# A change to a kernel

A Trainium2 kernel in raw Bass. Each change is traced through the code before it is run; then its result is given, and at the end why.

## The inputs

From the reference program:

~~~python
D_MODEL = 1024
BATCH = 1
SEQ = 2048
DEPTH = 1
D_MIX = D_MODEL
HEAD_DIM = 64
W_A = D_MIX // 4
W_B = D_MIX // 4
W_C = D_MIX - W_A - W_B
N_HEADS_A = W_A // HEAD_DIM
N_Q_HEADS = W_C // HEAD_DIM
GQA_GROUP = 4
N_KV_HEADS = N_Q_HEADS // GQA_GROUP
KV_W = N_KV_HEADS * HEAD_DIM
CHUNK = 128
CONV_WIDTH = 31
CONV_PAD = CONV_WIDTH // 2
WINDOW = 128
BLOCK = 128
N_BUCKETS = 32
MAX_DISTANCE = 128
LN_EPS = 1e-5
NEG_INF = -1e30
DEEPNORM_ALPHA = (2 * DEPTH) ** 0.25
DEEPNORM_BETA = (8 * DEPTH) ** -0.25
SPLITS = (W_A, W_A, W_A,
          W_B, W_B, W_B,
          W_C, KV_W, KV_W, W_C)
D_IN = 3 * W_A + 3 * W_B + 2 * W_C + 2 * KV_W
ATTN_WIDTH = 3 * D_MODEL // 4
N_ATTN_HEADS = ATTN_WIDTH // HEAD_DIM
CONV_WIDTH_2 = D_MODEL - ATTN_WIDTH
MIX_WIDTH = ATTN_WIDTH + CONV_WIDTH_2
IN_WIDTH = 4 * ATTN_WIDTH + 4 * CONV_WIDTH_2
CONV_K = 3
DILATED_PATTERNS = ((128, 1), (512, 4), (2048, 16))
ROPE_THETA = 10000.0
NORM_EPS = 1e-6
_drawn_inputs = setup_inputs
def setup_inputs(seed=0):
    out = dict(first_inputs(seed))
    for name, value in second_inputs(seed + 1).items():
        if name != "x":
            out[name + "_2"] = value
    return out
def setup_inputs(seed=0):
    import zlib
    import numpy as np
    out = dict(_drawn_inputs(seed))
    spreads = {}
    factors = {'gmlp_ln_g': 7.308,
     'gmlp_ln_b': 8.0,
     'b_spatial': 3.601,
     'conv_b': 8.0,
     'conv_ln_g': 6.17,
     'conv_ln_b': 8.0,
     'attn_sink': 64.0,
     'rel_bias': 3.238,
     'norm_pre_g_2': 3.735,
     'norm_post_g_2': 46.444}
    for name, (base, spread) in spreads.items():
        noise = np.random.default_rng([zlib.crc32(name.encode()), seed]).standard_normal(out[name].shape)
        drawn = base * np.exp(spread * noise) if base else spread * noise
        out[name] = __import__('jax').numpy.asarray(drawn.astype(out[name].dtype))
    for name, factor in factors.items():
        out[name] = (out[name] * factor).astype(out[name].dtype)
    return out
~~~

## The kernel

This version passes the check below. Parts that the changes do not touch are left out, as marked.

~~~python
import concourse.bass as bass
from concourse import mybir
F32 = mybir.dt.float32
FR = mybir.dt.float32r
FH = mybir.dt.float16
BF = mybir.dt.bfloat16
ALU = mybir.AluOpType
ACT = mybir.ActivationFunctionType
S, D = 2048, 1024
NT = S // 128
NEG = -1e30
LN_EPS = 1e-5
RMS_EPS = 1e-6
DEEPNORM = 2 ** 0.25
PATTERNS = (1, 4, 16)
PSCALE = 1024.0
# ... lines 17 to 35 left out
    def wait(self, *after):
        for sem, n in flat(after):
            if self.seen.get(sem, 0) < n:
                self.seen[sem] = n
                self.eng.wait_ge(sem.h, n)
    def do(self, fn, *after, sem=None, by=1):
        self.wait(*after)
        ins = fn(self.eng)
        if sem is None:
            return None
        ins.then_inc(sem.h, by)
        return sem.bump(by)
class Ring:
    def __init__(self, bufs, sems=None):
        self.bufs, self.sems = bufs, sems
        self.free = [[] for _ in bufs]
        self.i = -1
    def take(self):
        self.i = (self.i + 1) % len(self.bufs)
        free, self.free[self.i] = self.free[self.i], []
        return self.i, self.bufs[self.i], free
def two_block_program(nc, A, out, ctx, stack):
    pe, act, dve, pool, sp = (Queue(e) for e in (nc.tensor, nc.scalar, nc.vector, nc.gpsimd, nc.sync))
    queues = (pe, act, dve, pool, sp)
    sems = []
# ... lines 61 to 66 left out
    def f(ap):
        return ap.bitcast(F32)
    p_tr, p_mm, p_s, p_pt, p_o = (sem("pe_" + n) for n in ("tr", "mm", "s", "pt", "o"))
    a_ev, a_hi, a_ex, a_pt = (sem("act_" + n) for n in ("ev", "hi", "ex", "pt"))
    d_st, d_ev, d_lo, d_mx, d_nm, d_pt, d_cv = (sem("dve_" + n) for n in ("st", "ev", "lo", "mx", "nm", "pt", "cv"))
    g_pw, g_w, g_el = (sem("pool_" + n) for n in ("pw", "w", "el"))
    m_const = sem("dma_const")
    slot_sems = {}
    def slots(name, n):
        if name not in slot_sems:
            slot_sems[name] = [sem(f"dma_{name}{i}") for i in range(n)]
        return slot_sems[name]
    marked = {}
    def phase_end():
        new = [(s, s.n) for s in sems if s.n > marked.get(s, 0)]
# ... lines 82 to 85 left out
    def sb(name, shape, dt=F32, scope=ctx):
        return scope.enter_context(nc.sbuf_tensor(name, shape, dt))
    banks = [ctx.enter_context(nc.psum_tensor(f"bank{i}", [128, 512], F32)) for i in range(8)]
    bank_free = [[] for _ in range(8)]
# ... lines 90 to 92 left out
        def take(self):
            self.i = (self.i + 1) % len(self.ids)
            b = self.ids[self.i]
            free, bank_free[b] = bank_free[b], []
            return b, banks[b], free
    def copy_hi(q):
        return (lambda e, o, i: e.activation(o, i, ACT.Copy)) if q is act else (lambda e, o, i: e.tensor_copy(o, i))
    ident = sb("ident", [128, 128])
    sink = sb("sink", [128, 8])
# ... lines 102 to 113 left out
    for dst, src in (
        (ident[:], A["c_ident"]),
        (sink[:], A["attn_sink"].partition_broadcast(128).rearrange("p a h -> p (a h)")),
        (gT[:], A["ln_in_g"].rearrange("(t p) -> p t", p=128)),
        (bT[:], A["ln_in_b"].rearrange("(t p) -> p t", p=128)),
        (g2T[:], A["norm_pre_g_2"].rearrange("(t p) -> p t", p=128)),
# ... lines 120 to 191 left out
        def __init__(self, tag, scope, w, n=2, width=256):
# ... lines 193 to 196 left out
        def load(self, cols, hi=None, lo=None):
            i, raw, free = self.raw.take()
            at = 0
            for c, n in cols:
                t = sp.do(lambda e, raw=raw, at=at, c=c, n=n: e.dma_start(raw[:, :, at:at + n], self.w[:, :, c:c + n]),
                          free, sem=self.raw.sems[i], by=16)
                at += n
            j = None
            hfree = []
            if hi is None:
                j, hb, hfree = self.hi.take()
                hi, lo = hb[:], self.lo[j][:]
            t_h = pool.do(lambda e, raw=raw, hi=hi: e.tensor_copy(hi, raw[:]), t, hfree, sem=g_w)
            t_l = pool.do(lambda e, raw=raw, hi=hi, lo=lo: e.tensor_tensor(lo, raw[:], f(hi), ALU.subtract), t_h, sem=g_w)
            self.raw.free[i] = [t_l]
            return j, hi, lo, t_l
# ... lines 213 to 221 left out
    class Dense:
        def __init__(self, weights, xh, xl, bk):
            self.w, self.xh, self.xl, self.bk, self.loaded = weights, xh, xl, bk, []
        def load(self, chunk):
            self.loaded.append((chunk, self.w.load(chunk[0])))
        def group(self, chunk, w, g, ready=None):
            (cols, kind, evacuate), (j, wh, wl, t_w) = chunk, w
            xh, xl = self.xh, self.xl
            pe.wait(t_w, ready)
            steps = {"f": ("f0", "f1"), "n": ("n0", "n1"), "fv": ("f0", "v")}[kind]
            for step in steps:
                b, bank, bfree = self.bk.take()
                pe.wait(bfree)
                if step[0] == "f":
                    u = int(step[1])
                    fs, ss = slice(128 * u, 128 * u + 128), slice(512 * g, 512 * g + 512)
                    t = products(bank[:], lambda k: (wh[:, k, fs], wl[:, k, fs]), lambda k: (xh[:, k, ss], xl[:, k, ss]), 8, p_mm)
                    i = 4 * u + g
                elif step[0] == "n":
                    i = 2 * g + int(step[1])
                    for u in range(2):
                        ss = slice(256 * i + 128 * u, 256 * i + 128 * u + 128)
                        t = products(bank[:, 256 * u:256 * u + 256], lambda k: (xh[:, k, ss], xl[:, k, ss]),
                                     lambda k: (wh[:, k, :], wl[:, k, :]), 8, p_mm)
                else:
                    i = 4 + g
                    for u in range(4):
                        ss = slice(512 * g + 128 * u, 512 * g + 128 * u + 128)
                        t = products(bank[:, 128 * u:128 * u + 128], lambda k: (xh[:, k, ss], xl[:, k, ss]),
                                     lambda k: (wh[:, k, 128:256], wl[:, k, 128:256]), 8, p_mm)
                bank_free[b] = flat_list(evacuate(bank, i, t))
                self.w.hi.free[j] = [t]
        def run(self, chunks, then=None):
# ... lines 255 to 257 left out
            for n, c in enumerate(chunks):
                if n + 1 < len(order):
                    self.load(order[n + 1])
                chunk, w = self.loaded.pop(0)
# ... lines 262 to 264 left out
        def run_with_norm(self, norm, first, then):
            for c in first:
                self.load(c)
            norm.scale(0)
            for g in range(4):
# ... lines 270 to 279 stand in the diff
        def __init__(self, tag, scope, n=3, t=2):
            self.f = Ring([sb(f"{tag}s{i}", [128, 512], scope=scope) for i in range(n)], slots("sf", 4))
            self.h = Ring([sb(f"{tag}sh{i}", [128, 512], FR, scope=scope) for i in range(2)], slots("sh", 2))
            self.l = Ring([sb(f"{tag}sl{i}", [128, 512], FR, scope=scope) for i in range(2)], slots("sl", 2))
            self.t = Ring([sb(f"{tag}st{i}", [128, 512], scope=scope) for i in range(t)])
        def store(self, ring, i, buf, dst, src, after):
            t = sp.do(lambda e: e.dma_start(dst, src), after, sem=ring.sems[i], by=16)
# ... lines 287 to 289 left out
        def plain(self, dst_of, func, scale=1.0):
            def evacuate(bank, i, t):
                j, buf, free = self.f.take()
# ... lines 293 to 297 left out
        def silu2(self, dst_of):
            def evacuate(bank, i, t):
# ... lines 300 to 302 left out
                t2 = dve.do(lambda e: e.scalar_tensor_tensor(buf[:], tb[:], 1.0, bank[:], ALU.add, ALU.mult), t1, free, sem=d_ev)
# ... lines 304 to 308 left out
        def split(self, src, scale, t, hi_dst, lo_dst, shape=None):
# ... lines 310 to 344 left out
    qh, ql = scratch("qh", [512, S]), scratch("ql", [512, S])
    kh, kl = scratch("kh", [128, S]), scratch("kl", [128, S])
# ... lines 347 to 398 left out
                        t1 = act.do(lambda e: e.activation(ain[:, cols], bank[:], ACT.Copy, scale=0.5), t, conv_state["free"], sem=a_ev)
# ... lines 400 to 439 left out
    with stack() as s1:
# ... lines 441 to 458 left out
                def load(i, dst, src):
                    return sp.do(lambda e: e.dma_start(dst, src), sem=ld[i], by=16)
# ... lines 461 to 528 left out
        with stack() as sc:
            bias = sb("bias", [128, 8, 384], scope=sc)
            with stack() as s2:
# ... lines 532 to 546 left out
                t6 = sp.do(lambda e: e.dma_start(toep, tt[:]), t5, sem=ld[3], by=16)
                for h in range(8):
                    src = bass.AP(toep.tensor, h * 512, [[1, 128], [1, 384]])
                    t7 = sp.do(lambda e, src=src, h=h: e.dma_start(brev[:, h, :], src), t6, sem=ld[4], by=16)
                for h in range(8):
                    b, bank, bfree = bk.take()
                    t8 = pe.do(lambda e, h=h, bank=bank: e.matmul(bank[:, 0:384], flip[:], brev[:, h, :], start=True, stop=True), bfree, t7, t_fl, sem=p_mm)
                    t9 = act.do(lambda e, h=h, bank=bank: e.activation(bias[:, h, :], bank[:, 0:384], ACT.Copy, scale=-1.0), t8, sem=a_ev)
                    bank_free[b] = [t9]
                phase_end()
            kT = [sb(f"kT{n}", [128, S], FR, scope=sc) for n in ("A", "B", "l")]
# ... lines 558 to 569 stand in the diff
            t_k = sp.do(lambda e: e.dma_start(f(kT[2][:]), kl), sem=ld[0], by=16)
# ... lines 571 to 642 stand in the diff
                                                      m_[:, 3, :].unsqueeze(2).to_broadcast([128, 8, 64]), ALU.mult), t4, t, sem=d_ev)
                bank_free[b] = [t5]
                mx.free[qs["mxi"]] = [t5]
                i, g, gfree = qs["gate"]
# ... lines 647 to 659 stand in the diff
                    if qbuf is not None:
                        qring.free[qbuf[0]] = [last_s]
                    i, buf, free = qring.take()
                    cols = slice(512 * (n // 4), 512 * (n // 4) + 512)
                    for hh in range(2):
                        for r in range(2):
                            src = (qh, ql)[hh ^ r][:, cols].rearrange("(j h p) s -> h p j s", h=2, p=64)[hh]
                            t_q = sp.do(lambda e: e.dma_start(f(buf[hh][64 * r:64 * r + 64, :, :]), src), free, sem=qring.sems[i], by=16)
                    qbuf = (i, buf, t_q)
# ... lines 669 to 683 stand in the diff
            wl_ = sb(f"{tag}L", [128, 8, D], FR, scope=scope)
            raw = Ring([sb(f"{tag}R{i}", [128, 8, 256], scope=scope) for i in range(2)], slots("w", 2))
            wv = w.rearrange("(t p) n -> p t n", p=128)
            toks = []
            for c in range(4):
                i, r, free = raw.take()
                cs = slice(256 * c, 256 * c + 256)
                t = sp.do(lambda e, r=r, cs=cs: e.dma_start(r[:], wv[:, :, cs]), free, sem=raw.sems[i], by=16)
                t1 = act.do(lambda e, r=r, cs=cs: e.activation(wh_[:, :, cs], r[:], ACT.Copy), t, sem=a_hi)
                t2 = dve.do(lambda e, r=r, cs=cs: e.tensor_tensor(wl_[:, :, cs], r[:], f(wh_[:, :, cs]), ALU.subtract), t1, sem=d_lo)
# ... lines 694 to 745 left out
                    t_n = pool.do(lambda e, xb=xb: e.tensor_tensor(xb[:], xb[:], bc["pb"][:], ALU.add), t_n, sem=g_el)
# ... lines 747 to 751 left out
    k2h, k2l = scratch("k2h", [768, S]), scratch("k2l", [768, S])
    v23 = scratch("v23", [S, 12 * 192], BF)
    sg2 = scratch("sg2", [S, 768])
    c2h, c2l = scratch("c2h", [256, S]), scratch("c2l", [256, S])
    part = [[scratch(f"part{i}_{j}", [S, 132]) for j in range(6)] for i in range(3)]
    y2 = scratch("y2", [S, 768])
    with stack() as sc:
# ... lines 759 to 773 left out
        with stack() as s2:
            stg = Stage("s2", s2, n=0)
            cosT = sb("cosT", [128, S], scope=s2)
# ... lines 777 to 780 left out
            t_cs = sp.do(lambda e: e.dma_start(cosT[:], A["c_cos"]), sem=ld[0], by=16)
            t_cs = sp.do(lambda e: e.dma_start(sinT[:], A["c_sin"]), sem=ld[0], by=16)
            rbk = Banks([6, 7])
            rope_todo = []
            def rope_flush():
                while rope_todo:
                    (k, qb, t1, dh, dl, r, c) = rope_todo.pop(0)
                    rb, rbank, rfree = rbk.take()
                    t2 = pe.do(lambda e: e.matmul(rbank[:], rotm[:], qb[:], start=True, stop=True), t1, rfree, t_rot, sem=p_mm)
# ... lines 790 to 796 stand in the diff
            def rope_evac(dh, dl, r0, scale):
                def evacuate(bank, i, t):
                    r, c = r0 + 128 * (i // 4), 512 * (i % 4)
                    rope_flush()
                    k, qb, qfree = qf.take()
                    t1 = act.do(lambda e: e.activation(qb[:], bank[:], ACT.Copy, scale=scale), t, qfree, sem=a_ev)
# ... lines 803 to 815 left out
        with stack() as s2:
# ... lines 817 to 822 left out
            def hc_chunk(c):
                state = {}
                def evacuate(bank, i, t):
# ... lines 826 to 829 left out
                        state[i] = act.do(lambda e: e.activation(uin[:, cols], bank[:], ACT.Copy), t, cs["free"], sem=a_ev)
                        return state[i]
                    t2 = dve.do(lambda e: e.tensor_tensor(uin[:, cols], bank[:], uin[:, cols], ALU.mult), t, state[i - 4], sem=d_cv)
# ... lines 833 to 841 left out
            def bg_chunk(c):
                state = {}
                def evacuate(bank, i, t):
# ... lines 845 to 850 left out
                    t1 = act.do(lambda e: e.activation(tb[:], bank[:], ACT.Tanh, scale=0.5), t, tfree, sem=a_ev)
                    t2 = dve.do(lambda e: e.scalar_tensor_tensor(tb[:], tb[:], 1.0, bank[:], ALU.add, ALU.mult), t1, sem=d_cv)
                    t3 = dve.do(lambda e: e.scalar_tensor_tensor(tb[:], tb[:], 0.5, acc[:, cols], ALU.mult, ALU.mult), t2, state[i - 4], sem=d_cv)
                    t4 = stg.split(tb[:], 1.0, t3, c2h[128 * c:128 * c + 128, cols], c2l[128 * c:128 * c + 128, cols])
# ... lines 855 to 858 left out
            gates = [([(G2 + 256 * c, 256)], "n", stg.silu2(nat(sg2, 256 * c))) for c in range(3)]
            chunks = [hc0, ([(B2, 128), (GC2, 128)], "f", bg_chunk(0)), gates[0],
                      ([(H2 + 128, 128), (C2 + 128, 128)], "f", hc_chunk(1)), ([(B2 + 128, 128), (GC2 + 128, 128)], "f", bg_chunk(1)),
                      *gates[1:]]
            mm.run(chunks)
            phase_end()
    with stack() as sc:
# ... lines 866 to 877 stand in the diff
        t_mask = sp.do(lambda e: e.dma_start(mask2[:], A["c_mask2"]), sem=ld[0], by=16)
        yo = slots("yo", 1)
        sbk, tbk, obk = Banks([0, 1, 2, 3]), Banks([4, 5]), Banks([6, 7])
        def load_pair(j):
            i, buf, free = qk.take()
            for hh in range(2):
                rows = slice(128 * j + 64 * hh, 128 * j + 64 * hh + 64)
                for r in range(2):
                    half = slice(64 * r, 64 * r + 64)
                    sp.do(lambda e: e.dma_start(f(buf[hh][half, :]), (q2h, q2l)[hh ^ r][rows, :]), free, sem=qk.sems[i], by=16)
                    sp.do(lambda e: e.dma_start(f(buf[2 + hh][half, :]), k2h[rows, :]), sem=qk.sems[i], by=16)
            t = sp.do(lambda e: e.dma_start(f(buf[4][:]), k2l[128 * j:128 * j + 128, :]), sem=qk.sems[i], by=16)
            return (i, buf, t)
        def rows_of(x, d, c, n):
            nb = NT // d
            v = x.rearrange("(b p r) c -> r p b c", p=128, r=d)
            if d == 16:
                yield slice(0, 16), x.rearrange("(p r) c -> p r c", r=16)[:, :, c:c + n]
            else:
                for r in range(d):
                    yield slice(r * nb, r * nb + nb), v[r][:, :, c:c + n]
        def load_values(j, d):
            i, buf, free = vr.take()
            for gs, view in rows_of(v23, d, 384 * j, 384):
                t = sp.do(lambda e: e.dma_start(buf[:, gs, :], view), free, sem=vr.sems[i], by=16)
            return (i, buf, t)
        def scores2(un):
            j, d, g, pair, val, o = un
            nb = NT // d
            r, b = g // nb, g % nb
            nk = 2 if b else 1
            w = 128 * nk
# ... lines 910 to 967 stand in the diff
                    pc = slice(w * hh + 128 * c, w * hh + 128 * c + 128)
                    for m, (a, part_) in enumerate(((ph, 0), (ph, 1), (ph, 2), (pl, 0), (pl, 1))):
                        vc = slice(192 * hh + 64 * part_, 192 * hh + 64 * part_ + 64)
                        first, last = c == 0 and m == 0, c == nk - 1 and m == 4
                        t = pe.do(lambda e: e.matmul(dst, a[:, pc], vt[:, v0 + c, vc], start=first, stop=last), sem=p_o if last and hh else None)
            pth.free[i] = [t]
            if g % 4 == 3:
                t5 = act.do(lambda e, buf=o["buf"]: e.activation(buf[:, g - 3:g + 1, 0:128], bank[:].rearrange("p (g c) -> p g c", g=4), ACT.Copy),
                            t, o["free"], sem=a_ev)
                bank_free[bnk] = [t5]
            if g == 15:
# ... lines 979 to 1046 stand in the diff
            oi, obuf, ofree = ob.take()
# ... lines 1048 to 1063 stand in the diff
        yn = Ring([sb(f"yn{i}", [128, 4, 768], scope=sc) for i in range(2)], slots("yn", 2))
        yt2 = Ring([[sb(f"y2t{n}{i}", [128, 8, 512], FR, scope=sc) for n in "hl"] for i in range(2)], slots("y2", 2))
        pg = sb("pg2", [128, D], scope=sc)
        xr = Ring([sb(f"x2r{i}", [128, D], scope=sc) for i in range(2)], slots("xr", 2))
        yo_ = Ring([sb(f"yo{i}", [128, D], scope=sc) for i in range(2)], slots("out", 2))
# ... lines 1069 to 1072 left out
        def turn(g):
# ... lines 1074 to 1079 left out
            for k in range(6):
# ... lines 1081 to 1086 left out
                t2 = dve.do(lambda e, k=k, bank=bank: e.tensor_tensor(ytl[:, k, :], bank[:], f(yth[:, k, :]), ALU.subtract), t1, sem=d_lo)
# ... lines 1088 to 1166 left out
~~~

## The check

Each version is built for the chip and then run in the instruction-level simulator with its race detector on. The run must end, and the outputs must be finite and agree with the reference within bounds. A version can fail by a data race, a semaphore race, a deadlock, NaN or inf, wrong values, a read of memory that it has not written, or a refusal by the build. The simulator fills memory that was never written with NaN and refuses most reads of bytes that still belong to an earlier tile. The race detector takes semaphore waits and drains, with what follows from them, as order. Queue order serves between TensorE's matmuls and transposes, except in the row-tile case below; on another engine it does not order a compute instruction's write after an earlier compute instruction's read, whatever the distance. It also counts as data races, when nothing orders them, two engines on one PSUM bank and 32-partition quadrant, reads included; two matmuls from different row tiles of one tiling mode into one bank and quadrant; and two Pool instructions in which different Q7 cores both read or both write the same 16 partitions, the cores being counted from each operand's start partition. A wait on an engine's compute instruction covers its earlier compute instructions. Most reads of SBUF or PSUM bytes last written under another tensor's name are refused, padding included.

## Change 1, to the kernel above

~~~diff
--- before.py
+++ after.py
@@ -270,10 +270,12 @@
                 t = norm.turn(g, self.bk)
                 if g < 3:
                     norm.scale(g + 1)
-                for chunk, w in self.loaded[:2]:
-                    self.group(chunk, w, g, t)
+                pair = self.loaded[:2]
+                self.group(*pair[0], g, t)
+                if g == 3:
+                    self.load(then)
+                self.group(*pair[1], g, t)
             self.loaded = self.loaded[2:]
-            self.load(then)
     def flat_list(x):
         return list(flat(x if isinstance(x, list) else [x]))
     class Stage:
@@ -558,12 +560,12 @@
             vt = sb("vt", [128, NT, 2 * 192], BF, scope=sc)
             nsink = sb("nsink", [128, 8], scope=sc)
             qring = Ring([[sb(f"qT{n}{i}", [128, 4, 512], FR, scope=sc) for n in "AB"] for i in range(2)], slots("q", 2))
-            gring = Ring([sb(f"cg{i}", [128, 512], scope=sc) for i in range(2)], slots("cg", 2))
-            smr = Ring([sb(f"sm{i}", [128, 384], scope=sc) for i in range(4)])
-            pr = Ring([sb(f"pr{i}", [128, 384], scope=sc) for i in range(4)])
+            gring = Ring([sb(f"cg{i}", [128, 512], scope=sc) for i in range(3)], slots("cg", 3))
+            smr = Ring([sb(f"sm{i}", [128, 384], scope=sc) for i in range(3)])
+            pr = Ring([sb(f"pr{i}", [128, 384], scope=sc) for i in range(5)])
             pth = Ring([sb(f"pth{i}", [128, 384], FH, scope=sc) for i in range(4)])
             ptl = [sb(f"ptl{i}", [128, 384], FH, scope=sc) for i in range(4)]
-            mx = Ring([sb(f"mx{i}", [128, 5, 8], scope=sc) for i in range(2)])
+            mx = Ring([sb(f"mx{i}", [128, 5, 8], scope=sc) for i in range(3)])
             for g in range(2):
                 for r in range(2):
                     sp.do(lambda e: e.dma_start(f(kT[g][64 * r:64 * r + 64, :]), kh[64 * g:64 * g + 64, :]), sem=ld[0], by=16)
@@ -571,72 +573,75 @@
             t_v = sp.do(lambda e: e.dma_start(vt[:], v3.rearrange("(t p) c -> p t c", p=128)), sem=ld[1], by=16)
             t_ns = dve.do(lambda e: e.tensor_scalar(nsink[:], sink[:], -1.0, None, ALU.mult), sem=d_nm)
             sbk, tbk, obk = Banks([0, 1, 2, 3]), Banks([4, 5]), Banks([6, 7])
-            pend = []
-            qs = None
-            def scores(n, j, qs):
+            def scores(n, h, qs):
                 lo_t, hi_t = max(n - 1, 0), min(n + 2, NT)
                 w = 128 * (hi_t - lo_t)
                 off = 128 * (lo_t - n + 1)
-                qq, t_q = qs["buf"], qs["t"]
-                bs_ = [sbk.take() for _ in range(2)]
-                pe.wait(t_q, t_k, bs_[0][2], bs_[1][2])
+                hh, j = h // 4, h % 4
+                q, pp = qs["buf"][hh], slice(64 * hh, 64 * hh + 64)
+                b, bank, bfree = sbk.take()
+                pe.wait(qs["t"], t_k, bfree)
                 qc, kc = slice(128 * (n % 4), 128 * (n % 4) + 128), slice(128 * lo_t, 128 * lo_t + w)
-                ts = []
-                for hh in range(2):
-                    pp, bank = slice(64 * hh, 64 * hh + 64), bs_[hh][1]
-                    pe.do(lambda e: e.matmul(bank[:, 0:w], qq[hh][:, j, qc], kT[hh][:, kc], start=True, stop=False))
-                    ts.append(pe.do(lambda e: e.matmul(bank[:, 0:w], qq[hh][pp, j, qc], kT[2][pp, kc], start=False, stop=True), sem=p_s))
-                qs["last"] = ts[1]
+                pe.do(lambda e: e.matmul(bank[:, 0:w], q[:, j, qc], kT[hh][:, kc], start=True, stop=False))
+                t = pe.do(lambda e: e.matmul(bank[:, 0:w], q[pp, j, qc], kT[2][pp, kc], start=False, stop=True), sem=p_s)
+                qs["last"] = t
                 m_ = qs["mx"]
-                out_ = []
-                for hh in range(2):
-                    h = j + 4 * hh
-                    b, bank, _ = bs_[hh]
-                    i, sm, free = smr.take()
-                    t2 = dve.do(lambda e: e.tensor_tensor_reduce(
-                        sm[:, 0:w], bank[:, 0:w], bias[:, h, off:off + w], 1.0, nsink[:, h:h + 1], ALU.add, ALU.min, m_[:, 0, h:h + 1]),
-                        ts[hh], t_ns, free, qs["mxfree"], sem=d_mx)
-                    bank_free[b] = [t2]
-                    k, pb, pfree = pr.take()
-                    t4 = act.do(lambda e: e.activation(
-                        pb[:, 0:w], sm[:, 0:w], ACT.Exp, bias=m_[:, 0, h:h + 1], scale=-1.0, accum_out=m_[:, 2, h:h + 1]),
-                        t2, pfree, qs["mxfree"], sem=a_ex)
-                    smr.free[i] = [t4]
-                    out_.append((n, h, lo_t, hi_t, w, k, pb, t4, qs))
-                return out_
-            def weigh(n, h, lo_t, hi_t, w, k, pb, t4, qs):
+                i, sm, free = smr.take()
+                t2 = dve.do(lambda e: e.tensor_tensor_reduce(
+                    sm[:, 0:w], bank[:, 0:w], bias[:, h, off:off + w], 1.0, nsink[:, h:h + 1], ALU.add, ALU.min, m_[:, 0, h:h + 1]),
+                    t, t_ns, free, qs["mxfree"], sem=d_mx)
+                bank_free[b] = [t2]
+                return {"n": n, "h": h, "t0": lo_t, "nk": hi_t - lo_t, "w": w, "qs": qs, "sm": (i, sm), "t_sm": t2}
+            def exps(u):
+                w, h, qs, (i, sm) = u["w"], u["h"], u["qs"], u["sm"]
+                m_ = qs["mx"]
+                k, pb, pfree = pr.take()
+                t = act.do(lambda e: e.activation(
+                    pb[:, 0:w], sm[:, 0:w], ACT.Exp, bias=m_[:, 0, h:h + 1], scale=-1.0, accum_out=m_[:, 2, h:h + 1]),
+                    u["t_sm"], pfree, qs["mxfree"], sem=a_ex)
+                smr.free[i] = [t]
+                u["p"], u["t_p"] = (k, pb), t
+                if h == 7:
+                    qs["t_ex"] = t
+                    t1 = dve.do(lambda e: e.tensor_tensor(m_[:, 3, :], sink[:], m_[:, 0, :], ALU.add), u["t_sm"], sem=d_nm)
+                    qs["t_sink"] = act.do(lambda e: e.activation(m_[:, 4, :], m_[:, 3, :], ACT.Exp), t1, sem=a_ev)
+            def turn1(u):
+                w, (k, pb) = u["w"], u["p"]
                 b, bank, bfree = tbk.take()
-                pe.wait(bfree, t4)
-                for c in range(hi_t - lo_t):
-                    t = pe.do(lambda e, c=c, bank=bank: e.transpose(bank[:, 128 * c:128 * c + 128], pb[:, 128 * c:128 * c + 128], ident[:]),
-                              sem=p_pt if c == hi_t - lo_t - 1 else None)
+                pe.wait(bfree, u["t_p"])
+                for c in range(u["nk"]):
+                    t = pe.do(lambda e: e.transpose(bank[:, 128 * c:128 * c + 128], pb[:, 128 * c:128 * c + 128], ident[:]),
+                              sem=p_pt if c == u["nk"] - 1 else None)
                 pr.free[k] = [t]
                 i, ph, pfree = pth.take()
+                u["t_h"] = act.do(lambda e: e.activation(ph[:, 0:w], bank[:, 0:w], ACT.Copy, scale=PSCALE), t, pfree, sem=a_pt)
+                u["ph"], u["tb"] = (i, ph), (b, bank)
+            def rest1(u):
+                w, (i, ph), (b, bank) = u["w"], u["ph"], u["tb"]
                 pl = ptl[i]
-                t1 = act.do(lambda e: e.activation(ph[:, 0:w], bank[:, 0:w], ACT.Copy, scale=PSCALE), t, pfree, sem=a_pt)
-                t2 = dve.do(lambda e: e.scalar_tensor_tensor(pl[:, 0:w], bank[:, 0:w], PSCALE, ph[:, 0:w], ALU.mult, ALU.subtract), t1, sem=d_pt)
-                bank_free[b] = [t2]
-                return (n, h, lo_t, hi_t, i, ph, pl, t1, t2, qs)
-            def gather(n, h, lo_t, hi_t, i, ph, pl, t1, t2, qs):
+                u["t_l"] = dve.do(lambda e: e.scalar_tensor_tensor(pl[:, 0:w], bank[:, 0:w], PSCALE, ph[:, 0:w], ALU.mult, ALU.subtract),
+                                  u["t_h"], sem=d_pt)
+                bank_free[b] = [u["t_l"]]
+            def gather(u):
+                h, qs, (i, ph) = u["h"], u["qs"], u["ph"]
+                pl = ptl[i]
+                if h == 0:
+                    qs["obank"] = obk.take()
                 dst = qs["obank"][1][:, 64 * h:64 * h + 64]
-                pe.wait(t1, t2, t_v, qs["obank"][2])
-                for c in range(hi_t - lo_t):
+                pe.wait(u["t_h"], u["t_l"], t_v, qs["obank"][2])
+                for c in range(u["nk"]):
                     pc = slice(128 * c, 128 * c + 128)
                     for m, (a, part) in enumerate(((ph, 0), (ph, 1), (ph, 2), (pl, 0), (pl, 1))):
                         v0 = 192 * (h // 4) + 64 * part
-                        last = c == hi_t - lo_t - 1 and m == 4
-                        t = pe.do(lambda e: e.matmul(dst, a[:, pc], vt[:, lo_t + c, v0:v0 + 64], start=(c == 0 and m == 0), stop=last),
+                        last = c == u["nk"] - 1 and m == 4
+                        t = pe.do(lambda e: e.matmul(dst, a[:, pc], vt[:, u["t0"] + c, v0:v0 + 64], start=(c == 0 and m == 0), stop=last),
                                   sem=p_o if last else None)
                 pth.free[i] = [t]
-                qs["heads"] += 1
-                if qs["heads"] == 8:
-                    finish(n, t, qs)
+                if h == 7:
+                    finish(u["n"], t, qs)
             def finish(n, t, qs):
                 m_, b, bank = qs["mx"], *qs["obank"][:2]
-                t_ex = (a_ex, qs["ex"])
-                t1 = dve.do(lambda e: e.tensor_tensor(m_[:, 3, :], sink[:], m_[:, 0, :], ALU.add), sem=d_nm)
-                t2 = act.do(lambda e: e.activation(m_[:, 4, :], m_[:, 3, :], ACT.Exp), t1, sem=a_ev)
-                t3 = dve.do(lambda e: e.tensor_tensor(m_[:, 2, :], m_[:, 2, :], m_[:, 4, :], ALU.add), t2, t_ex, sem=d_nm)
+                t3 = dve.do(lambda e: e.tensor_tensor(m_[:, 2, :], m_[:, 2, :], m_[:, 4, :], ALU.add), qs["t_sink"], qs["t_ex"], sem=d_nm)
                 t4 = dve.do(lambda e: e.reciprocal(m_[:, 3, :], m_[:, 2, :]), t3, sem=d_nm)
                 yv = Y[:, n, 512:1024].rearrange("p (h d) -> p h d", h=8)
                 t5 = dve.do(lambda e: e.tensor_tensor(yv, bank[:].rearrange("p (h d) -> p h d", h=8),
@@ -647,13 +652,20 @@
                 t6 = dve.do(lambda e: e.scalar_tensor_tensor(Y[:, n, 512:1024], Y[:, n, 512:1024], 0.5 / PSCALE, g[:], ALU.mult, ALU.mult),
                             t5, qs["t_gate"], sem=d_ev)
                 gring.free[i] = [t6]
-            stage1, stage2 = [], []
+            flight = []
             def step(new):
-                nonlocal stage1, stage2
-                for u_ in stage2:
-                    gather(*u_)
-                stage2 = [weigh(*u_) for u_ in stage1]
-                stage1 = new
+                flight.insert(0, scores(*new) if new else None)
+                old = flight[3] if len(flight) > 3 else None
+                if old:
+                    turn1(old)
+                if flight[0]:
+                    exps(flight[0])
+                if old:
+                    rest1(old)
+                if len(flight) > 5:
+                    done = flight.pop()
+                    if done:
+                        gather(done)
             qbuf = None
             for n in range(NT):
                 if n % 4 == 0:
@@ -669,15 +681,12 @@
                 mi, m_, mfree = mx.take()
                 gi = gring.take()
                 t_gate = sp.do(lambda e, n=n, g=gi[1]: e.dma_start(g[:], scg[128 * n:128 * n + 128, :]), gi[2], sem=gring.sems[gi[0]], by=16)
-                qs = {"buf": qbuf[1], "t": qbuf[2], "mx": m_, "mxi": mi, "mxfree": mfree, "gate": gi, "t_gate": t_gate,
-                      "obank": obk.take(), "heads": 0}
-                for j in range(4):
-                    new = scores(n, j, qs)
-                    qs["ex"] = a_ex.n
-                    step(new)
+                qs = {"buf": qbuf[1], "t": qbuf[2], "mx": m_, "mxi": mi, "mxfree": mfree, "gate": gi, "t_gate": t_gate}
+                for h in range(8):
+                    step((n, h, qs))
                 last_s = qs["last"]
-            step([])
-            step([])
+            for _ in range(5):
+                step(None)
             phase_end()
         def split_weights(tag, scope, w):
             wh_ = sb(f"{tag}H", [128, 8, D], FR, scope=scope)
@@ -790,7 +799,7 @@
                     m, tb, tfree = stg.t.take()
                     t3 = dve.do(lambda e: e.tensor_tensor(tb[:], rbank[:], sinT[:, c:c + 512], ALU.mult), t2, tfree, t_cs, sem=d_ev)
                     bank_free[rb] = [t3]
-                    t4 = pool.do(lambda e: e.tensor_tensor(qb[:], qb[:], cosT[:, c:c + 512], ALU.mult), t2, t_cs, sem=g_el)
+                    t4 = dve.do(lambda e: e.tensor_tensor(qb[:], qb[:], cosT[:, c:c + 512], ALU.mult), t2, t_cs, sem=d_ev)
                     t5 = dve.do(lambda e: e.tensor_tensor(qb[:], qb[:], tb[:], ALU.add), t3, t4, sem=d_ev)
                     stg.t.free[m] = [t5]
                     qf.free[k] = [stg.split(qb[:], 1.0, t5, dh[r:r + 128, c:c + 512], dl[r:r + 128, c:c + 512])]
@@ -866,12 +875,12 @@
         qk = Ring([[sb(f"qk{n}{i}", [128, S], FR, scope=sc) for n in ("qA", "qB", "kA", "kB", "kl")] for i in range(2)], slots("qk", 2))
         vr = Ring([sb(f"v2{i}", [128, 16, 384], BF, scope=sc) for i in range(2)], slots("v2", 2))
         ob = Ring([sb(f"ob{i}", [128, 16, 132], scope=sc) for i in range(2)], slots("ob", 2))
-        smr = Ring([sb(f"s2m{i}", [128, 256], scope=sc) for i in range(4)])
-        pr = Ring([sb(f"p2r{i}", [128, 2, 256], scope=sc) for i in range(2)])
-        pth = Ring([sb(f"p2h{i}", [128, 512], FH, scope=sc) for i in range(2)])
-        ptl = [sb(f"p2l{i}", [128, 512], FH, scope=sc) for i in range(2)]
-        cm = Ring([sb("cm", [128, 8, 3, 132], scope=sc)], slots("cm", 1))
-        gt = Ring([sb("gt", [128, 8, 128], scope=sc)], slots("gt", 1))
+        smr = Ring([sb(f"s2m{i}", [128, 2, 256], scope=sc) for i in range(3)])
+        pr = Ring([sb(f"p2r{i}", [128, 2, 256], scope=sc) for i in range(5)])
+        pth = Ring([sb(f"p2h{i}", [128, 512], FH, scope=sc) for i in range(4)])
+        ptl = [sb(f"p2l{i}", [128, 512], FH, scope=sc) for i in range(4)]
+        cm = Ring([sb(f"cm{i}", [128, 8, 3, 132], scope=sc) for i in range(2)], slots("cm", 2))
+        gt = Ring([sb(f"gt{i}", [128, 8, 128], scope=sc) for i in range(2)], slots("gt", 2))
         sm4 = sb("sm4", [128, 4, 8, 2], scope=sc)
         ct = sb("ct", [128, 3, 8, 2], scope=sc)
         mask2 = sb("mask2", [128, 256], scope=sc)
@@ -910,58 +919,60 @@
             qi, buf, t_q = pair
             q0, k0 = r + d * 128 * b, r + d * 128 * (b - nk + 1)
             qc, kc = slice(q0, q0 + d * 127 + 1, d), slice(k0, k0 + d * (w - 1) + 1, d)
-            bs_ = [sbk.take() for _ in range(2)]
-            pe.wait(t_q, bs_[0][2], bs_[1][2])
-            ts = []
+            bnk, bank, bfree = sbk.take()
+            pe.wait(t_q, bfree)
             for hh in range(2):
-                pp, bank = slice(64 * hh, 64 * hh + 64), bs_[hh][1]
-                pe.do(lambda e: e.matmul(bank[:, 0:w], buf[hh][:, qc], buf[2 + hh][:, kc], start=True, stop=False))
-                ts.append(pe.do(lambda e: e.matmul(bank[:, 0:w], buf[hh][pp, qc], buf[4][pp, kc], start=False, stop=True), sem=p_s))
-            o["last_s"] = ts[1]
-            t2s = []
-            sms = []
+                pp, dst = slice(64 * hh, 64 * hh + 64), bank[:, 256 * hh:256 * hh + w]
+                pe.do(lambda e: e.matmul(dst, buf[hh][:, qc], buf[2 + hh][:, kc], start=True, stop=False))
+                t = pe.do(lambda e: e.matmul(dst, buf[hh][pp, qc], buf[4][pp, kc], start=False, stop=True), sem=p_s if hh else None)
+            o["last_s"] = t
+            i, sm, free = smr.take()
             for hh in range(2):
-                bnk, bank, _ = bs_[hh]
-                i, sm, free = smr.take()
                 t2 = dve.do(lambda e: e.tensor_tensor_reduce(
-                    sm[:, 0:w], bank[:, 0:w], mask2[:, 256 - w:256], 1.0, -NEG, ALU.add, ALU.min, o["buf"][:, g, 128 + hh:129 + hh]),
-                    ts[hh], free, o["free"], t_mask, sem=d_mx)
-                bank_free[bnk] = [t2]
-                t2s.append(t2)
-                sms.append((i, sm))
+                    sm[:, hh, 0:w], bank[:, 256 * hh:256 * hh + w], mask2[:, 256 - w:256], 1.0, -NEG, ALU.add, ALU.min,
+                    o["buf"][:, g, 128 + hh:129 + hh]), t, free, o["free"], t_mask, sem=d_mx)
+            bank_free[bnk] = [t2]
+            return {"un": un, "nk": nk, "w": w, "sm": (i, sm), "t_sm": t2}
+        def exps2(u):
+            g, o = u["un"][2], u["un"][5]
+            i, sm = u["sm"]
             k, pb, pfree = pr.take()
+            w = u["w"]
             for hh in range(2):
-                i, sm = sms[hh]
-                t4 = act.do(lambda e: e.activation(
-                    pb[:, hh, 0:w], sm[:, 0:w], ACT.Exp, bias=o["buf"][:, g, 128 + hh:129 + hh], scale=-1.0,
-                    accum_out=o["buf"][:, g, 130 + hh:131 + hh]),
-                    t2s[hh], pfree, o["free"], sem=a_ex)
-                smr.free[i] = [t4]
-            return (un, nk, w, k, pb, t4)
-        def weigh2(un, nk, w, k, pb, t4):
+                t = act.do(lambda e: e.activation(
+                    pb[:, hh, 0:w], sm[:, hh, 0:w], ACT.Exp, bias=o["buf"][:, g, 128 + hh:129 + hh], scale=-1.0,
+                    accum_out=o["buf"][:, g, 130 + hh:131 + hh]), u["t_sm"], pfree, o["free"], sem=a_ex)
+            smr.free[i] = [t]
+            u["p"], u["t_p"] = (k, pb), t
+        def turn2(u):
+            nk, w = u["nk"], u["w"]
+            k, pb = u["p"]
             b, bank, bfree = tbk.take()
-            pe.wait(bfree, t4)
+            pe.wait(bfree, u["t_p"])
             for hh in range(2):
                 for c in range(nk):
-                    t = pe.do(lambda e, c=c, hh=hh: e.transpose(bank[:, w * hh + 128 * c:w * hh + 128 * c + 128],
-                                                               pb[:, hh, 128 * c:128 * c + 128], ident[:]),
+                    t = pe.do(lambda e: e.transpose(bank[:, w * hh + 128 * c:w * hh + 128 * c + 128], pb[:, hh, 128 * c:128 * c + 128], ident[:]),
                               sem=p_pt if (hh, c) == (1, nk - 1) else None)
             pr.free[k] = [t]
             i, ph, pfree = pth.take()
+            u["t_h"] = act.do(lambda e: e.activation(ph[:, 0:2 * w], bank[:, 0:2 * w], ACT.Copy, scale=PSCALE), t, pfree, sem=a_pt)
+            u["ph"], u["tb"] = (i, ph), (b, bank)
+        def rest2(u):
+            w, (i, ph), (b, bank) = u["w"], u["ph"], u["tb"]
             pl = ptl[i]
-            t1 = act.do(lambda e: e.activation(ph[:, 0:2 * w], bank[:, 0:2 * w], ACT.Copy, scale=PSCALE), t, pfree, sem=a_pt)
-            t2 = dve.do(lambda e: e.scalar_tensor_tensor(pl[:, 0:2 * w], bank[:, 0:2 * w], PSCALE, ph[:, 0:2 * w], ALU.mult, ALU.subtract), t1, sem=d_pt)
-            bank_free[b] = [t2]
-            return (un, nk, w, i, ph, pl, t2)
-        def gather2(un, nk, w, i, ph, pl, t2):
-            j, d, g, pair, val, o = un
+            u["t_l"] = dve.do(lambda e: e.scalar_tensor_tensor(pl[:, 0:2 * w], bank[:, 0:2 * w], PSCALE, ph[:, 0:2 * w], ALU.mult, ALU.subtract),
+                              u["t_h"], sem=d_pt)
+            bank_free[b] = [u["t_l"]]
+        def gather2(u):
+            j, d, g, pair, val, o = u["un"]
+            nk, w, (i, ph) = u["nk"], u["w"], u["ph"]
+            pl = ptl[i]
             vi, vt, t_v = val
-            b0 = (g % (NT // d)) - nk + 1
-            v0 = (g // (NT // d)) * (NT // d) + b0
+            v0 = (g // (NT // d)) * (NT // d) + (g % (NT // d)) - nk + 1
             if g % 4 == 0:
                 o["obank"] = obk.take()
             bnk, bank, bfree = o["obank"]
-            pe.wait(t2, t_v, bfree)
+            pe.wait(u["t_h"], u["t_l"], t_v, bfree)
             for hh in range(2):
                 dst = bank[:, 128 * (g % 4) + 64 * hh:128 * (g % 4) + 64 * hh + 64]
                 for c in range(nk):
@@ -979,68 +990,83 @@
                 vr.free[vi] = [t]
                 toks = []
                 for gs, view in rows_of(part[PATTERNS.index(d)][j], d, 0, 132):
-                    toks.append(sp.do(lambda e, gs=gs, view=view, buf=o["buf"]: e.dma_start(view, buf[:, gs, :]), t5, (d_mx, d_mx.n), (a_ex, a_ex.n),
-                                      sem=ob.sems[o["i"]], by=16))
+                    toks.append(sp.do(lambda e: e.dma_start(view, o["buf"][:, gs, :]), t5, (d_mx, d_mx.n), (a_ex, a_ex.n), sem=ob.sems[o["i"]], by=16))
                 ob.free[o["i"]] = [toks[-1]]
                 pair_done[j].append(toks[-1])
                 if d == 16:
                     qk.free[pair[0]] = [o["last_s"]]
-                    combine(j)
+                    combining.extend([combine(j, 0), combine(j, 1)])
         pair_done = [[] for _ in range(6)]
-        def combine(j):
-            for half in range(2):
-                combine_half(j, half)
-        def combine_half(j, half):
-            if True:
-                i, c, free = cm.take()
-                rows = slice(1024 * half, 1024 * half + 1024)
-                for n in range(3):
-                    t_c = sp.do(lambda e, n=n: e.dma_start(c[:, :, n, :], part[n][j][rows, :].rearrange("(t p) c -> p t c", p=128)),
-                                free, pair_done[j], sem=cm.sems[i], by=16)
-                k, g, gfree = gt.take()
-                t_g = sp.do(lambda e: e.dma_start(g[:], sg2[rows, 128 * j:128 * j + 128].rearrange("(t p) c -> p t c", p=128)),
-                            gfree, sem=gt.sems[k], by=16)
-                m = [c[:, :, n, 128:130] for n in range(3)]
-                den = [c[:, :, n, 130:132] for n in range(3)]
-                M, E = sm4[:, 3], [sm4[:, n] for n in range(3)]
-                t = dve.do(lambda e: e.tensor_tensor(M, m[0], m[1], ALU.min), t_c, combine_free, sem=d_st)
-                t = dve.do(lambda e: e.tensor_tensor(M, M, m[2], ALU.min), t, sem=d_st)
-                for n in range(3):
-                    t1 = dve.do(lambda e, n=n: e.tensor_tensor(E[n], M, m[n], ALU.subtract), t, sem=d_st)
-                t = act.do(lambda e: e.activation(sm4[:, 0:3], sm4[:, 0:3], ACT.Exp), t1, sem=a_ev)
-                for n in range(3):
-                    t1 = dve.do(lambda e, n=n: e.tensor_tensor(ct[:, n], E[n], den[n], ALU.mult), t, combine_free, sem=d_st)
-                t = dve.do(lambda e: e.tensor_tensor(M, ct[:, 0], ct[:, 1], ALU.add), t1, sem=d_st)
-                t = dve.do(lambda e: e.tensor_tensor(M, M, ct[:, 2], ALU.add), t, sem=d_st)
-                t = dve.do(lambda e: e.reciprocal(M, M), t, sem=d_st)
-                for n in range(3):
-                    t1 = dve.do(lambda e, n=n: e.tensor_tensor(ct[:, n], E[n], M, ALU.mult), t, sem=d_st)
-                tm = []
-                for n in range(3):
-                    N = c[:, :, n, 0:128].rearrange("p t (h d) -> p t h d", h=2)
-                    for hh in range(2):
-                        tm.append(pool.do(lambda e, N=N, n=n, hh=hh: e.tensor_tensor(
-                            N[:, :, hh, :], N[:, :, hh, :], ct[:, n, :, hh:hh + 1].to_broadcast([128, 8, 64]), ALU.mult), t1, sem=g_el))
-                O = [c[:, :, n, 0:128] for n in range(3)]
-                t = pool.do(lambda e: e.tensor_tensor(O[0], O[0], O[1], ALU.add), tm, sem=g_el)
-                t = pool.do(lambda e: e.tensor_tensor(O[0], O[0], O[2], ALU.add), t, sem=g_el)
-                t = dve.do(lambda e: e.scalar_tensor_tensor(g[:], O[0], 0.5 / PSCALE, g[:], ALU.mult, ALU.mult), t, t_g, sem=d_ev)
-                combine_free[:] = [t, tm]
-                cm.free[i] = [t]
-                gt.free[k] = [sp.do(lambda e: e.dma_start(y2[rows, 128 * j:128 * j + 128].rearrange("(t p) c -> p t c", p=128), g[:]),
-                                    t, sem=yo[0], by=16)]
+        combining = []
+        def combine(j, half):
+            i, c, free = cm.take()
+            rows = slice(1024 * half, 1024 * half + 1024)
+            for n in range(3):
+                t_c = sp.do(lambda e: e.dma_start(c[:, :, n, :], part[n][j][rows, :].rearrange("(t p) c -> p t c", p=128)),
+                            free, pair_done[j], sem=cm.sems[i], by=16)
+            k, g, gfree = gt.take()
+            t_g = sp.do(lambda e: e.dma_start(g[:], sg2[rows, 128 * j:128 * j + 128].rearrange("(t p) c -> p t c", p=128)),
+                        gfree, sem=gt.sems[k], by=16)
+            m = [c[:, :, n, 128:130] for n in range(3)]
+            den = [c[:, :, n, 130:132] for n in range(3)]
+            M, E = sm4[:, 3], [sm4[:, n] for n in range(3)]
+            for _ in range(4):
+                yield
+            t = dve.do(lambda e: e.tensor_tensor(M, m[0], m[1], ALU.min), t_c, combine_free, sem=d_st)
+            t = dve.do(lambda e: e.tensor_tensor(M, M, m[2], ALU.min), t, sem=d_st)
+            for n in range(3):
+                t1 = dve.do(lambda e: e.tensor_tensor(E[n], M, m[n], ALU.subtract), t, sem=d_st)
+            yield
+            t = act.do(lambda e: e.activation(sm4[:, 0:3], sm4[:, 0:3], ACT.Exp), t1, sem=a_ev)
+            yield
+            for n in range(3):
+                t1 = dve.do(lambda e: e.tensor_tensor(ct[:, n], E[n], den[n], ALU.mult), t, combine_free, sem=d_st)
+            t = dve.do(lambda e: e.tensor_tensor(M, ct[:, 0], ct[:, 1], ALU.add), t1, sem=d_st)
+            t = dve.do(lambda e: e.tensor_tensor(M, M, ct[:, 2], ALU.add), t, sem=d_st)
+            t = dve.do(lambda e: e.reciprocal(M, M), t, sem=d_st)
+            t = dve.do(lambda e: e.tensor_scalar(M, M, 0.5 / PSCALE, None, ALU.mult), t, sem=d_st)
+            for n in range(3):
+                t1 = dve.do(lambda e: e.tensor_tensor(ct[:, n], E[n], M, ALU.mult), t, sem=d_st)
+            yield
+            tm = []
+            for n in range(3):
+                N = c[:, :, n, 0:128].rearrange("p t (h d) -> p t h d", h=2)
+                for hh in range(2):
+                    tm.append(pool.do(lambda e: e.tensor_tensor(
+                        N[:, :, hh, :], N[:, :, hh, :], ct[:, n, :, hh:hh + 1].to_broadcast([128, 8, 64]), ALU.mult), t1, sem=g_el))
+            O = [c[:, :, n, 0:128] for n in range(3)]
+            t = pool.do(lambda e: e.tensor_tensor(O[0], O[0], O[1], ALU.add), tm, sem=g_el)
+            t = pool.do(lambda e: e.tensor_tensor(O[0], O[0], O[2], ALU.add), t, sem=g_el)
+            t = pool.do(lambda e: e.tensor_tensor(g[:], O[0], g[:], ALU.mult), t, t_g, sem=g_el)
+            combine_free[:] = [t]
+            cm.free[i] = [t]
+            for _ in range(8):
+                yield
+            gt.free[k] = [sp.do(lambda e: e.dma_start(y2[rows, 128 * j:128 * j + 128].rearrange("(t p) c -> p t c", p=128), g[:]),
+                                t, sem=yo[0], by=16)]
         combine_free = []
-        units = []
-        for j in range(6):
-            for d in PATTERNS:
-                units.append((j, d))
-        st1, st2 = [], []
+        def combine_on():
+            if combining:
+                try:
+                    next(combining[0])
+                except StopIteration:
+                    combining.pop(0)
+        flight = []
         def step2(new):
-            nonlocal st1, st2
-            for u_ in st2:
-                gather2(*u_)
-            st2 = [weigh2(*u_) for u_ in st1]
-            st1 = new
+            flight.insert(0, scores2(new) if new else None)
+            old = flight[3] if len(flight) > 3 else None
+            if old:
+                turn2(old)
+            if flight[0]:
+                exps2(flight[0])
+            if old:
+                rest2(old)
+            if len(flight) > 5:
+                done = flight.pop()
+                if done:
+                    gather2(done)
+            combine_on()
+        units = [(j, d) for j in range(6) for d in PATTERNS]
         pair = load_pair(0)
         val = load_values(0, 1)
         for n, (j, d) in enumerate(units):
@@ -1048,16 +1074,18 @@
             o = {"i": oi, "buf": obuf, "free": ofree}
             nxt = None
             for g in range(16):
-                step2([scores2((j, d, g, pair, val, o))])
-                if g == 3 and n + 1 < len(units):
+                step2((j, d, g, pair, val, o))
+                if g == 6 and n + 1 < len(units):
                     nxt = load_values(*units[n + 1])
-                if g == 3 and d == 1 and j + 1 < 6:
+                if g == 6 and d == 1 and j + 1 < 6:
                     next_pair = load_pair(j + 1)
             val = nxt
             if d == 16 and j + 1 < 6:
                 pair = next_pair
-        step2([])
-        step2([])
+        for _ in range(5):
+            step2(None)
+        while combining:
+            combine_on()
         phase_end()
     with stack() as sc:
         wh_, wl_, t_w = split_weights("wp", sc, A["w_out_2"])
~~~

### Trace

1. The diff, in order.
 - `run_with_norm`: `self.load(then)` moves between the two groups of g == 3.
 - Block 1 attention rings: `cg` 3 buffers and 3 semaphores, `sm` 3, `pr` 5, `mx` 3.
 - Block 1 steps: one head per step, in a five-step `flight`. Banks 0-3 hold scores, 4-5 transposes, 6-7 outputs.
 - `rope_flush`: the cosine product moves from Pool to DVE, semaphore `d_ev`.
 - Block 2 rings: `s2m` 3 of [128, 2, 256], `p2r` 5, `p2h`/`p2l` 4, `cm` 2, `gt` 2, each of the last two with two semaphores.
 - `scores2`: both halves go into one bank.
 - `combine`: now a generator. The last product is on Pool, and the y2 store still uses `yo[0]`.
 - Driver: prefetch at g == 6, five empty steps, then a drain of `combining`.

2. `run_with_norm`. Could the early load overwrite weights in use? `self.load(then)` takes the hi slot after slot 1, which is slot 0. `group(*pair[0], 3, t)` has just set `self.w.hi.free[j] = [t]` for it, and Pool waits on that `p_mm` token. `pair` is captured before the append, and `self.loaded[2:]` keeps the new entry. Slot 0's last reader is the matmul waited on.

3. Block 1 rings. The unit of step s runs `exps` at s, `turn1`/`rest1` at s+3 and `gather` at s+5.
 - `pr` is taken at s and freed at s+3, with reuse at s+5.
 - `pth` is taken at s+3 and freed at s+5, with reuse at s+7.
 - `ptl[i]` is written by DVE after `t_h`, and that ACT copy waited for `pfree`, so the earlier gather is ordered.
 - `smr` is freed inside its own step.
 - In `turn1` the PE waits for `bfree`, the DVE token of the bank's last reader. ACT then DVE read the bank, and DVE waits for `t_h`.
 - The output bank is taken at h == 0. Block n finishes at step 8n+12, and the gather that reuses its bank comes at 8n+21.

4. `mx`. Is `m_[:, 3, :]` written early over live data? In `exps` at h == 7, DVE waits for `u["t_sm"]`, the last `d_mx` value of the block, so all eight minima are in. ACT waits for that sum before writing row 4. `t3` waits for `t_sink` and `t_ex`, and the reciprocal rewrites row 3 after `t3`. Block n+3 reuses the slot behind `mxfree`, which is t5 of block n. Rows 0, 2, 3 and 4 each have a wait between writer and reader.

5. Rope. `t4` waits for `t2`, the PE's read of `qb`, and for `t_cs`. `t5` waits for both `t3` and `t4`. Both inputs of the new DVE product are in SBUF and span all 128 partitions. No neighbour is left unordered.

6. Block 2 space, per partition: qk 81920, v2 24576, ob 16896, s2m 6144, p2r 10240, p2h 4096, p2l 4096, cm 25344, gt 8192, small tiles 1472. The sum is 182976 of about 212992 bytes. About 30000 bytes remain for the outer tiles, some of whose lines are left out. Nothing printed exceeds the limit.

7. `scores2`. Both halves write one bank: full K matmul, rows 0-63, full K matmul, rows 64-127, outputs at columns 0:w and 256:256+w. The second `start=True` clears bits, but the first group has finished accumulating, so the values hold. Do the two 64-row matmuls race? They are different row tiles of one mode in the same bank and quadrants, and the wait-free PE queue holds both. A full-array matmul stands between them. Queue order serves from the first row tile to the full one and from the full one to the second, which gives a transitive order. A strictly pairwise detector could still object, so this stays a possible fault.

8. Block 2 rings. The gather of g = 15 of unit n runs at g = 4 of unit n+1. The prefetch at g == 6 therefore finds `vr.free` and `qk.free` already set. `ob` of unit n+2 is taken after unit n set its free token. The order is kept.

9. `combine` arithmetic. `combine_free` is the last Pool token. Pool's sequence began after a wait on the final `ct` products, so `M`, `E` and `ct` are free for the next half. The added `tensor_scalar` on `M` waits for the reciprocal, and the factor 0.5/PSCALE is applied once. The Pool product into `g` waits for `t_g`. All its operands are SBUF and start at partition 0, so each core keeps its own partitions.

10. The y2 store: `gt.free[k] = [sp.do(... dma_start(y2...), t, sem=yo[0], by=16)]`. There are now two `gt` buffers, while `yo = slots("yo", 1)` is one semaphore. Can a wait be met by the wrong increments? Number the halves k = 0..11, with B the value of `yo[0]` before them.
 - k = 0 takes gt0, and its store S0 brings the semaphore to B+16.
 - k = 1 takes gt1 with an empty free list. Its store S1, to B+32, waits only for Pool's product of half 1.
 - That product depends on the cm and gt loads of half 1 and on `combine_free`. None of these waits for S0's semaphore, `yo[0]`.
 - k = 2 takes gt0 again, and before the load of `g` SP waits for `yo[0]` >= B+16.

11. Is S1 already issued by then? Only `combining[0]` advances, and S1 is issued on the call that ends generator 1, before generator 2 starts. S0 and S1 are thus both issued before SP waits for B+16. SP has made no wait on this semaphore after S0, so `seen` does not elide the wait. The Trainium skill's DMA page says that two DMAs in flight on one semaphore can fill each other's count, since up to 16 engines post separately. If nothing else orders S1 behind S0, B+16 may be reached with part of S1's increments while S0 is still reading gt0.

12. Did the earlier form have this? With one `gt` buffer, half k waited for store k-1 before loading, so at most one store was outstanding. The second buffer removes that wait. A middle trip, k = 6, waits for S4 at B+80 with S5 issued, and the last, k = 11, waits for S9 with S10 issued. Every half from k = 2 on repeats the pattern. The new `cm`, `gt` and `cg` slots have their own semaphores, and the multi-DMA loads are awaited at their full totals.

13. Weighing. The shared `yo[0]` wait comes with the next store already issued on every schedule, by construction of the code, and is first met at the third half. The row-tile pair of step 7 would be met earlier but has the full-array matmul between its members. The forecast is a semaphore race on `yo[0]`, with a PSUM race as the lesser alternative.

Verdict before the run: it fails with a semaphore race (chance of passing: 12 in 100).

### Result

The version failed with a data race.

~~~text
PsumBankConflict: PSUM bank conflict (core 0): PE WRITE(bank0) and the earlier PE WRITE(bank0) both use PSUM bank 0, partitions 0-31, and nothing orders them: the earlier instruction is PE instruction #11511 and engine PE is only synchronized with PE instructions through #11509. PSUM collision: two Tensor Engine matmuls from different row tiles (stationary operands at SBUF partitions 0 and 64, tiling mode 64x128) write the same PSUM bank quadrant (partitions 0-127 and 0-127) without ordering. The PE array runs different row tiles of one tiling mode concurrently; on trn2 this is NRT error 1004 (PSUM_COLLISION) at 4 or more fp32 columns per matmul and silently wrong sums at 1-2 columns.
Prior Instruction I-18785 :  PE Matmult out=[dt.float32@bank0_set:[[512, 128], [1, 128]]] in=[dt.float32r@qkkl0_set:[[2048, 64], [1, 128]], dt.float32r@qkqA0_set:[[2048, 64], [1, 128]]] start_tensor_calc=False stop_tensor_calc=True tile_size=(64, 128) tile_position=(0, 0) 
Current Instruction I-18787 :  PE Matmult out=[dt.float32@bank0_set+256:[[512, 128], [1, 128]]] in=[dt.float32r@qkkl0_set+131072:[[2048, 64], [1, 128]], dt.float32r@qkqB0_set+131072:[[2048, 64], [1, 128]]] start_tensor_calc=False stop_tensor_calc=True tile_size=(64, 128) tile_position=(64, 0)  update:S[pe_s]++1
~~~

## Trying a fix

Step 7 names the pair: I-18785 (partition 0) and I-18787 (partition 64) write bank0, while PE is synchronized only through #11509, before #11511. A completion wait between them is supplied; the shared bank can stay. The shared `yo[0]` of steps 10 to 12 is replaced too.

~~~diff
--- before.py
+++ after.py
@@ -922,8 +922,9 @@
             bnk, bank, bfree = sbk.take()
             pe.wait(t_q, bfree)
+            t = []
             for hh in range(2):
                 pp, dst = slice(64 * hh, 64 * hh + 64), bank[:, 256 * hh:256 * hh + w]
                 pe.do(lambda e: e.matmul(dst, buf[hh][:, qc], buf[2 + hh][:, kc], start=True, stop=False))
-                t = pe.do(lambda e: e.matmul(dst, buf[hh][pp, qc], buf[4][pp, kc], start=False, stop=True), sem=p_s if hh else None)
+                t = pe.do(lambda e: e.matmul(dst, buf[hh][pp, qc], buf[4][pp, kc], start=False, stop=True), t, sem=p_s)
             o["last_s"] = t
             i, sm, free = smr.take()
@@ -1044,5 +1045,5 @@
                 yield
             gt.free[k] = [sp.do(lambda e: e.dma_start(y2[rows, 128 * j:128 * j + 128].rearrange("(t p) c -> p t c", p=128), g[:]),
-                                t, sem=yo[0], by=16)]
+                                t, sem=gt.sems[k], by=16)]
         combine_free = []
         def combine_on():
~~~

The second row tile now waits for the first one's `p_s` increment, so the pair is ordered; reuse of the bank still follows DVE's reads. Each `gt` semaphore alternates load and store: Pool awaits the load before the store, and SP awaits the store before the next load. No tile or semaphore is added, and `p_s` counts two per unit with tokens following. The remaining risk is a fault in the later part of block 2, which the stopped run never reached. Chance of passing: 87 in 100.

The patched version passed the check.

The run confirms that one completion wait between the two row tiles satisfies the check with both halves still in one bank; it was not run on a chip. The patch cures the fault at the cost of one more PE wait per unit. Moving the y2 store to `gt.sems[k]` was not tested alone, so the run does not prove that it was needed. The line `yo = slots("yo", 1)` now serves no printed store and could go if no left-out line uses it.

## Why change 1 failed

The rule that decides is the check's own: queue order serves between TensorE's matmuls and transposes, except between different row tiles of one tiling mode in one bank and quadrant, so a full-array matmul queued between two of them supplies no order. Before the change each half took its own bank in `bs_`, so the two row tiles of a unit never shared one. The Trainium skill's PSUM page measured error 1004 for colliding row tiles of one mode at 4 or more columns; whether the failing order collides on a chip was not run.

The trace in hindsight. Step 7 found the exact pair but kept it only as a possible fault, on this ground: "Queue order serves from the first row tile to the full one and from the full one to the second, which gives a transitive order." That chain was assumed. The diff also showed two `sbk.take()` calls becoming one. Step 13 repeated the closure and ranked this fault second.

Steps 10 to 12 find that nothing printed orders S1's increments behind SP's wait. The end of step 11, "while S0 is still reading gt0", goes too far. Within one ring a later packet's write comes after an earlier packet's read, and the load of `g` for half 1 is issued after S0, has the same 128-partition shape and is awaited by Pool before S1. If both are spread alike over the same rings, S0's reads are over before S1 is issued. Step 13 put a race on `yo[0]` first, but the failing run stopped at the first scores of block 2, before any such store, and the patched version no longer counts the stores there. No run shown therefore says whether the check would have reported it.

To carry over. When a change merges two PSUM banks into one, list the partition slices of every matmul into it: two row tiles of one mode that write the same quadrant need a wait or an explicit drain between them, and this checker does not accept a full-array matmul in between as order.
